# A change to a kernel

A Trainium2 kernel in raw Bass for eight cores. Each change is traced through the code before it is run; then its result is given, and at the end why.

## The inputs

From the reference program:

~~~python
D_MODEL = 1024
BATCH = 2
SEQ = 8192
DEPTH = 1
D_MIX = D_MODEL
CONF_WIDTH = D_MIX // 2
SCONV_WIDTH = D_MIX - CONF_WIDTH
CONF_KERNEL = 31
SCONV_KERNEL = 3
D_IN = 2 * CONF_WIDTH + 3 * SCONV_WIDTH
N_GROUPS = 4
EXPERTS_PER_GROUP = 4
N_EXPERTS = N_GROUPS * EXPERTS_PER_GROUP
TOP_K_IN_GROUP = 2
D_EXPERT = 256
D_PLE = 256
LN_EPS = 1e-5
ALPHA = (2.0 * DEPTH) ** 0.25
BETA = (8.0 * DEPTH) ** -0.25
def setup_inputs(seed: int = 0) -> dict:
    key = jax.random.key(seed)
    ks = jax.random.split(key, 32)
    f32 = jnp.float32
    nrm = lambda k, shape, s: jax.random.normal(k, shape, f32) * s
    L = DEPTH
    return {
        "x": nrm(ks[0], (BATCH, SEQ, D_MODEL), 1.0),
        "p": nrm(ks[1], (DEPTH, BATCH, SEQ, D_PLE), 1.0),
        "ln_in_g": 1.0 + nrm(ks[2], (D_MODEL,), 0.02),
        "ln_in_b": nrm(ks[3], (D_MODEL,), 0.02),
        "w_in": nrm(ks[4], (L, D_MODEL, D_IN), D_MODEL ** -0.5),
        "b_in": nrm(ks[5], (L, D_IN), 0.02),
        "conf_dw_w": nrm(ks[6], (L, CONF_KERNEL, CONF_WIDTH), CONF_KERNEL ** -0.5),
        "conf_dw_b": nrm(ks[7], (L, CONF_WIDTH), 0.02),
        "conf_ln_g": 1.0 + nrm(ks[8], (L, CONF_WIDTH), 0.02),
        "conf_ln_b": nrm(ks[9], (L, CONF_WIDTH), 0.02),
        "sc_w": nrm(ks[10], (L, SCONV_KERNEL, SCONV_WIDTH), SCONV_KERNEL ** -0.5),
        "sc_b": nrm(ks[11], (L, SCONV_WIDTH), 0.02),
        "w_out": nrm(ks[12], (L, D_MIX, D_MODEL), BETA * D_MIX ** -0.5),
        "b_out": nrm(ks[13], (L, D_MODEL), 0.02),
        "ln1_g": 1.0 + nrm(ks[14], (L, D_MODEL), 0.02),
        "ln1_b": nrm(ks[15], (L, D_MODEL), 0.02),
        "w_rg": nrm(ks[16], (L, D_MODEL, N_GROUPS), D_MODEL ** -0.5),
        "b_rg": nrm(ks[17], (L, N_GROUPS), 0.01),
        "w_re": nrm(ks[18], (L, D_MODEL, N_EXPERTS), D_MODEL ** -0.5),
        "b_re": nrm(ks[19], (L, N_EXPERTS), 0.01),
        "w_gate": nrm(ks[20], (L, N_EXPERTS, D_MODEL, D_EXPERT), D_MODEL ** -0.5),
        "w_up": nrm(ks[21], (L, N_EXPERTS, D_MODEL, D_EXPERT), D_MODEL ** -0.5),
        "w_down": nrm(ks[22], (L, N_EXPERTS, D_EXPERT, D_MODEL), BETA * D_EXPERT ** -0.5),
        "w_pg": nrm(ks[23], (L, D_MODEL, D_MODEL), D_MODEL ** -0.5),
        "b_pg": nrm(ks[24], (L, D_MODEL), 0.02),
        "w_pp": nrm(ks[25], (L, D_PLE, D_MODEL), BETA * D_PLE ** -0.5),
        "ln2_g": 1.0 + nrm(ks[26], (L, D_MODEL), 0.02),
        "ln2_b": nrm(ks[27], (L, D_MODEL), 0.02),
    }
~~~

## The kernel

This version passes the check below. Parts that the changes do not touch are left out, as marked.

~~~python
import contextlib
import numpy as np
import concourse.bass as bass
import concourse.mybir as mybir
from concourse.bass_utils import run_bass_kernel_spmd
F32 = mybir.dt.float32
I32 = mybir.dt.int32
BF16 = mybir.dt.bfloat16
AF = mybir.ActivationFunctionType
ALU = mybir.AluOpType
AX = mybir.AxisListType
NCORES = 8
SBUF0 = 16512
SBUF_SIZE = 212800
NT = 2048
HALO = 32
D = 1024
DIN = 2560
NE = 16
DE = 256
DPLE = 256
NSLOT = 128
NCLASS = 24
EPS = 1e-5
ALPHA = 2.0 ** 0.25
BIG = 1.0e30
PP_BIN = 0
PP_LNG = 20
PP_LNB = 28
PP_DWW = 36
PP_DWB = 160
PP_CLG = 164
PP_CLB = 168
PP_SCW = 172
PP_SCB = 184
PP_MASK = 188
PP_N = 189
R_LNIG, R_LNIB, R_L1G, R_L1B, R_L2G, R_L2B, R_BOUT, R_BPG, R_CDB = [i * 1024 for i in range(9)]
class SemBook:
    def __init__(self, nc, stack):
        self.nc = nc
        self.stack = stack
        self.by_name = {}
    def __call__(self, name):
        if name not in self.by_name:
            self.by_name[name] = self.nc.alloc_semaphore(name="s_" + name)
        return self.by_name[name]
class Turn:
    def __init__(self, sem):
        self.eng = None
        self.sem = sem
        self.n = 0
    def on(self, eng):
        self.eng = eng
        return self
    def step(self, ins):
        ins.then_inc(self.sem, 1)
        self.n += 1
    def sync(self):
        if self.n:
            self.eng.wait_ge(self.sem, self.n)
class Area:
    def __init__(self, nc, start, end):
        self.nc = nc
        self.at = SBUF0 + start
        self.end = SBUF0 + end
    def __call__(self, name, shape, dtype):
        size = 2 if dtype == BF16 else 4
        for n in shape[1:]:
            size *= n
        t = self.nc.alloc_sbuf_tensor_at(name, shape, dtype, offset=self.at)
        self.at += (size + 31) // 32 * 32
        assert self.at <= self.end, (name, self.at - SBUF0)
        return t
def build_nc():
    nc = bass.Bass("TRN2", target_bir_lowering=False)
    dt_in = lambda n, s: nc.dram_tensor(n, s, F32, kind="ExternalInput").ap()
# ... lines 78 to 95 left out
    out = nc.dram_tensor("out", [NT, D], F32, kind="ExternalOutput").ap()
    x1_dram = nc.dram_tensor("x1_spill", [NT, D], F32).ap()
    xh_dram = nc.dram_tensor("xh_spill", [NT + NSLOT, D], BF16).ap()
    y_dram = nc.dram_tensor("y_spill", [NT, D], F32).ap()
    g_dram = nc.dram_tensor("g_spill", [512, 4, 520], BF16).ap()
    flags_dram = nc.dram_tensor("flags_spill", [1, 16], I32).ap()
# ... lines 102 to 106 left out
    with contextlib.ExitStack() as st:
        sm = SemBook(nc, st)
        dve_in_order = Turn(sm("dve_in_order"))
        banks = [st.enter_context(nc.psum_tensor("pb%d" % i, [128, 512], F32)) for i in range(8)]
        def bkb(i):
            return banks[i][:].bitcast(BF16)
# ... lines 113 to 131 left out
        def ppc(c, n=1):
            return pps[:, c:c + n]
# ... lines 134 to 140 left out
        NRES = 5
        one = Area(nc, 116736, SBUF_SIZE)
# ... lines 143 to 156 left out
        G = one("G", [128, 16, 136], BF16)
# ... lines 158 to 198 left out
        JA = 20
# ... lines 200 to 203 left out
        hs = [slice(0, 512), slice(512, 1024)]
# ... lines 205 to 207 left out
        NSLOTS = 45
        def at_ct(p):
            return 8 * p + 8
        def at_out(g):
            return 8 * (g // 4) + 9 + g % 4
        def at_ln1(g):
            return 8 * (g // 4) + 13 + g % 4 if g < 12 else at_out(g) + 1
        def at_xt(g):
            return at_ln1(g) + 1
        def at_logit(g):
            return at_ln1(g) + 2
        def at_top(p):
            return (20, 28, 37, 40)[p]
        def tiles_at(k, slot_of, n=16):
            return [g for g in range(n) if slot_of(g) == k]
        def nproj(sl):
            return 2 if sl < 4 else 3
# ... lines 225 to 242 left out
        USE = {key: n for n, key in enumerate(use_order)}
        def bank_of(*key):
            return banks[USE[key] % 7]
        def free_sem(*key):
            return sm("bank_free%d" % (USE[key] % 7))
        def slab_cols(sl):
            return (sl * 256, 256) if sl < 4 else (1024 + (sl - 4) * 384, 384)
        def rows_of(dram, g, first=0):
            r0 = first + 512 * (g // 4)
            return dram[r0:r0 + 512, :].rearrange("(u q) d -> q u d", q=4)[g % 4]
# ... lines 253 to 256 left out
        def load_expert(eng, e_, part):
            wgu, wd = wslot[e_ % 12]
            if part == 0:
                eng.dma_start(out=wgu[:, :, 0:256], in_=w_gate[e_].rearrange("(dc p) f -> p dc f", p=128)).then_inc(
                    sm("w_exp%d" % (e_ % 12)), 16)
            elif part == 1:
                eng.dma_start(out=wgu[:, :, 256:512], in_=w_up[e_].rearrange("(dc p) f -> p dc f", p=128)).then_inc(
                    sm("w_exp%d" % (e_ % 12)), 16)
            else:
                eng.dma_start(out=wd[:], in_=w_down[e_].rearrange("(fc p) d -> p fc d", p=128)).then_inc(
                    sm("w_exp%d" % (e_ % 12)), 16)
        def mixer_sync(eng):
            def full(*key):
                eng.wait_ge(sm("bank_full"), USE[key] + 1)
# ... lines 271 to 336 left out
            def bank(*key):
                n = USE[key]
                if n >= 7:
                    eng.wait_ge(sm("bank_free%d" % (n % 7)), n // 7)
                return banks[n % 7]
            def transposes(tt):
                for j in range(4):
                    eng.wait_ge(sm("xcb_done"), 4 * tt + j + 1)
                for dc in range(8):
                    b = bank("x", tt, dc)[:].bitcast(BF16)
                    for j in range(4):
                        i_ = eng.transpose(b[:, j * 128:(j + 1) * 128], chunk(xcb[j], dc), idb[:])
                    i_.then_inc(sm("bank_full"), 1)
# ... lines 350 to 470 left out
        def mixer_scalar(eng):
            def full(*key):
                eng.wait_ge(sm("bank_full"), USE[key] + 1)
            def taps_of(j0, j1):
                for j in range(j0, j1):
                    i_ = eng.activation(wt_taps[:, :, j], wk[:], AF.Copy, bias=0.0, scale=mask32[:, j:j + 1])
                return i_
            def evacuate(tt):
                if tt >= 2:
                    full("pj", tt - 2, 7, 2)
                for dc in range(0, 8, 2 if tt == 0 else 1):
                    full("x", tt, dc)
                    i_ = eng.activation(xnT[tt % 2][:, dc, :], bank_of("x", tt, dc)[:].bitcast(BF16)[:, 0:512], AF.Identity,
                                        bias=ppc(PP_LNB + dc), scale=ppc(PP_LNG + dc))
                    i_.then_inc(free_sem("x", tt, dc), 1)
                    n = USE["x", tt, dc]
                    eng.wait_ge(sm("bank_free%d" % (n % 7)), n // 7 + 1)
                    eng.sem_inc(sm("xnT_done"), 1)
            eng.wait_ge(sm("xh_stats"), 1)
            eng.activation(rs_in[0:32, 16:17], mv_in[0:32, 16, 1:2], AF.Sqrt, bias=EPS, scale=1.0).then_inc(sm("xh_std"), 1)
            eng.wait_ge(sm("wk_in"), 32)
            taps_of(0, 4)
            eng.wait_ge(sm("x_stats"), 4)
            eng.activation(rs_in[:, 0:4], mv_in[:, 0:4, 1], AF.Sqrt, bias=EPS, scale=1.0).then_inc(sm("x_std"), 1)
            eng.wait_ge(sm("pps_in"), 16)
            full("xh")
# ... lines 497 to 503 left out
            for k in range(NSLOTS):
# ... lines 505 to 509 left out
                if tt < 4:
# ... lines 511 to 515 left out
                    if sl < 4:
                        eng.activation(sv[n % 3][:], bank_of("pj", tt, sl, 1)[:], AF.Sigmoid, bias=ppc(PP_BIN + 2 * i + 1),
                                       scale=1.0).then_inc(free_sem("pj", tt, sl, 1), 1)
                    else:
                        eng.activation(sv[n % 3][:], bank_of("pj", tt, sl, 1)[:], AF.Identity,
                                       bias=ppc(PP_BIN + 8 + 3 * i + 1), scale=1.0).then_inc(free_sem("pj", tt, sl, 1), 1)
                if tt == 0:
                    full("halo", sl)
                    if sl < 4:
                        if i >= 1:
                            eng.wait_ge(sm("glu_h1"), i)
                        eng.activation(htmp[0][:], bank_of("halo", sl)[:, 32:64], AF.Sigmoid, bias=ppc(PP_BIN + 2 * i + 1),
                                       scale=1.0).then_inc(sm("halo_sig"), 1)
                    else:
                        if i >= 1:
                            eng.wait_ge(sm("cv_h1"), i)
                        eng.activation(htmp[2][:], bank_of("halo", sl)[:, 32:64], AF.Identity, bias=ppc(PP_BIN + 8 + 3 * i + 1),
                                       scale=1.0).then_inc(sm("halo_v"), 1)
                for p in tiles_at(k, at_ct, 4):
                    if p >= 1:
                        full("o", 4 * p - 1, 1)
                    for i in range(4):
                        full("ct", p, i)
                        eng.activation(catA[:, i, :], bank_of("ct", p, i)[:], AF.Silu, bias=ppc(PP_CLB + i),
                                       scale=ppc(PP_CLG + i)).then_inc(free_sem("ct", p, i), 1)
                for p in tiles_at(k, at_top, 4):
                    eng.wait_ge(sm("dg_done"), p + 1)
                    eng.activation(exg[:], dg[:], AF.Exp, bias=0.0, scale=1.0).then_inc(sm("exg_done"), 1)
                    eng.wait_ge(sm("e21_in"), p + 1)
                    eng.activation(e21[:], e21[:], AF.Exp, bias=0.0, scale=1.0).then_inc(sm("e21_done"), 1)
                if sl == 5 and 1 <= tt <= 3:
                    g0 = 4 * (tt - 1)
                    eng.wait_ge(sm("mv1_done"), g0 + 4)
                    eng.activation(rs1[:, g0:g0 + 4], mv1[:, g0:g0 + 4, 1], AF.Sqrt, bias=EPS, scale=1.0).then_inc(sm("std1_done"), 4)
                for g in tiles_at(k, at_out):
                    if g >= 12:
                        eng.wait_ge(sm("mv1_done"), g + 1)
                        eng.activation(rs1[:, g:g + 1], mv1[:, g, 1:2], AF.Sqrt, bias=EPS, scale=1.0).then_inc(sm("std1_done"), 1)
                if sl == 5 and tt < 3:
                    g0 = 4 * (tt + 1)
                    eng.wait_ge(sm("x_stats"), g0 + 4)
                    eng.activation(rs_in[:, g0:g0 + 4], mv_in[:, g0:g0 + 4, 1], AF.Sqrt, bias=EPS, scale=1.0).then_inc(sm("x_std"), 1)
                if sl == 7 and tt < 4:
                    eng.wait_ge(sm("c_mv"), 4 * (tt + 1))
                    if tt >= 1:
                        eng.wait_ge(sm("c_norm"), 4 * tt)
                    eng.activation(crs[:], cmv[:, :, 1], AF.Sqrt, bias=EPS, scale=1.0).then_inc(sm("c_std"), 1)
                if sl == 7 and tt < 3:
                    evacuate(tt + 1)
# ... lines 565 to 575 left out
        def mixer_vector(eng):
            own = dve_in_order.on(eng)
            def seq(ins):
                own.step(ins)
                own.sync()
            def full(*key):
                eng.wait_ge(sm("bank_full"), USE[key] + 1)
            def freed(*key):
                n = USE[key]
                eng.wait_ge(sm("bank_free%d" % (n % 7)), n // 7 + 1)
            def x_stats(tt, j):
                g = tt * 4 + j
                eng.wait_ge(sm("rows_in%d" % j), 16 * (tt + 1))
                eng.bn_stats(sth[:, j, 0, :], xt4[:, j, 0:512])
                seq(eng.bn_stats(sth[:, j, 1, :], xt4[:, j, 512:1024]))
                eng.bn_aggr(mv_in[:, g, :], sth[:, j, :, :]).then_inc(sm("x_stats"), 1)
            def x_norm(tt):
                g0 = tt * 4
                eng.wait_ge(sm("x_std"), tt + 1)
                seq(eng.reciprocal(rs_in[:, g0:g0 + 4], rs_in[:, g0:g0 + 4]))
                for j in range(4):
                    g = g0 + j
                    eng.tensor_scalar(xcb[j], two(xt4[:, j, :]), mv_in[:, g, 0:1], rs_in[:, g:g + 1],
                                      ALU.subtract, ALU.mult).then_inc(sm("xcb_done"), 1)
            def taps(o, cv_, w, t_):
                return eng.scalar_tensor_tensor(o, cv_, ppc(w), t_, ALU.mult, ALU.add)
# ... lines 602 to 604 left out
            seq(eng.bn_stats(sth[0:32, 4, 1, :], xth[:, 512:1024]))
            eng.bn_aggr(mv_in[0:32, 16, :], sth[0:32, 4, :, :]).then_inc(sm("xh_stats"), 1)
            for j in range(4):
                x_stats(0, j)
# ... lines 609 to 615 left out
            for dc in range(1, 8, 2):
# ... lines 617 to 619 left out
                eng.tensor_scalar(xnT[0][:, dc, :], bank_of("x", 0, dc)[:].bitcast(BF16)[:, 0:512], ppc(PP_LNG + dc),
                                  ppc(PP_LNB + dc), ALU.mult, ALU.add).then_inc(free_sem("x", 0, dc), 1)
                freed("x", 0, dc)
                eng.sem_inc(sm("xnT_odd"), 1)
# ... lines 624 to 628 left out
            for k in range(NSLOTS):
# ... lines 630 to 641 left out
                if tt < 4 and sl < 4:
# ... lines 643 to 648 left out
                    eng.scalar_tensor_tensor(gl[n % 2][:, :, 8:136], quad(bank_of("pj", tt, sl, 0)[:]), ppc(PP_BIN + 2 * i),
                                             quad(sv[k % 3][:]), ALU.add, ALU.mult).then_inc(free_sem("pj", tt, sl, 0), 1)
                    freed("pj", tt, sl, 0)
                    eng.sem_inc(sm("sv_done"), 1)
                    if tt > 0:
                        eng.sem_inc(sm("glu_done"), 1)
                    else:
                        eng.wait_ge(sm("halo_sig"), i + 1)
                        eng.scalar_tensor_tensor(htmp[1][:], bank_of("halo", sl)[:, 0:32], ppc(PP_BIN + 2 * i), htmp[0][:],
                                                 ALU.add, ALU.mult).then_inc(free_sem("halo", sl), 1)
                        freed("halo", sl)
                        eng.sem_inc(sm("glu_h1"), 1)
# ... lines 661 to 663 left out
                if tt < 4 and sl >= 4:
# ... lines 665 to 670 left out
                    eng.scalar_tensor_tensor(cv[:, i % 2, :, 1:129], quad(bank_of("pj", tt, sl, 0)[:]), ppc(cb_),
                                             quad(sv[k % 3][:]), ALU.add, ALU.mult).then_inc(free_sem("pj", tt, sl, 0), 1)
                    freed("pj", tt, sl, 0)
                    eng.sem_inc(sm("sv_done"), 1)
# ... lines 675 to 698 left out
                if tt < 4 and sl in (5, 6):
                    for i in (2 * (sl - 5), 2 * (sl - 5) + 1):
# ... lines 701 to 705 left out
                        eng.tensor_tensor(cvo[:, :, 128 * i:128 * i + 128].rearrange("p s (r j) -> p r s j", r=4),
                                          bank_of("cv", tt, i)[:].rearrange("p (r s j) -> p r s j", r=4, s=4),
                                          bc_cb[:, 128 * i:128 * i + 128].rearrange("p (r j) -> p r j", r=4).unsqueeze(2).to_broadcast(
                                              [128, 4, 4, 32]), ALU.add).then_inc(free_sem("cv", tt, i), 1)
                    if sl == 6:
                        for i in range(4):
# ... lines 712 to 720 left out
                if k == 7:
                    eng.wait_ge(sm("b_const_in"), 176)
                    for part in (0, 32):
                        seq(eng.scalar_tensor_tensor(brow_f[part:part + 1, :], brow_f2[part:part + 1, :], ALPHA,
                                                     brow_f[part:part + 1, :], ALU.mult, ALU.add))
                        seq(eng.tensor_copy(brow_hl[part:part + 1, :], brow_f[part:part + 1, :]))
                    eng.tensor_tensor(brow_hl[32:33, :], brow_f[32:33, :], brow_hl[32:33, :], ALU.subtract).then_inc(
                        sm("brow_done"), 1)
                    eng.tensor_copy(tri_b[:], tri_f[:]).then_inc(sm("tri_done"), 1)
# ... lines 730 to 734 left out
                for g in tiles_at(k, at_out):
                    own.sync()
                    for h in range(2):
                        full("o", g, h)
                        eng.scalar_tensor_tensor(res[g % NRES][:, hs[h]], res[g % NRES][:, hs[h]], rs_in[:, g:g + 1],
                                                 bank_of("o", g, h)[:], ALU.mult, ALU.add).then_inc(free_sem("o", g, h), 1)
                    freed("o", g, 0)
                    eng.bn_stats(st1[:, g % 4, 0, :], res[g % NRES][:, 0:512])
                    freed("o", g, 1)
                    seq(eng.bn_stats(st1[:, g % 4, 1, :], res[g % NRES][:, 512:1024]))
                    eng.bn_aggr(mv1[:, g, :], st1[:, g % 4, :, :]).then_inc(sm("mv1_done"), 1)
                for g in tiles_at(k, at_ln1):
                    r_ = res[g % NRES]
# ... lines 748 to 754 left out
                    seq(eng.scalar_tensor_tensor(r_[:], r_[:], mv1[:, g, 0:1], bc_g1[:], ALU.subtract, ALU.mult))
                    eng.scalar_tensor_tensor(r_[:], r_[:], rs1[:, g:g + 1], bc_b1[:], ALU.mult, ALU.add).then_inc(
                        sm("x1_done"), 1)
                if tt < 3 and sl < 4:
# ... lines 759 to 761 left out
                for p in tiles_at(k, at_top, 4):
                    lgG = lg[p % 2][:, :, 0:4]
                    lgE4 = lg[p % 2][:, :, 4:20].rearrange("p a (g e) -> p a g e", g=4)
                    seq(eng.tensor_reduce(gmax[:], lgG, AX.X, ALU.max))
                    eng.tensor_tensor(dg[:], lgG, bc4(gmax), ALU.subtract).then_inc(sm("dg_done"), 1)
                    seq(eng.tensor_tensor(eq[:], lgG, bc4(gmax), ALU.is_equal))
                    seq(eng.tensor_tensor(eq[:], eq[:], prio, ALU.mult))
# ... lines 769 to 778 left out
                    seq(eng.tensor_reduce(m2_[:], le[:], AX.X, ALU.max))
                    eng.tensor_tensor(e21[:], m2_[:], m1[:], ALU.subtract).then_inc(sm("e21_in"), 1)
                    seq(eng.tensor_tensor(eq[:], le[:], bc4(m2_), ALU.is_equal))
                    seq(eng.tensor_tensor(eq[:], eq[:], prio, ALU.mult))
# ... lines 783 to 860 left out
            def full(*key):
                eng.wait_ge(sm("bank_full"), USE[key] + 1)
            def load_slab(s):
                c0, ncol = slab_cols(s % 8)
                if s >= 3:
                    b_ = s - 3
                    full("pj", b_ // 8, b_ % 8, nproj(b_ % 8) - 1)
                    if b_ < 8:
                        full("halo", b_)
                eng.dma_start(out=wslab[s % 3][:, :, 0:ncol], in_=w_in_v[:, :, c0:c0 + ncol]).then_inc(
                    sm("w_in%d" % (s % 3)), 16)
# ... lines 872 to 908 left out
        NYB = 3
# ... lines 910 to 912 left out
        PAIRS = [(a, b) for a in range(4) for b in range(a + 1, 4)]
        def expert_of(u):
            return 4 * (u // 12) + PAIRS[(u // 2) % 6][u % 2]
        def y_banks(i):
            return banks[4 + 2 * (i % 2)], banks[5 + 2 * (i % 2)]
        OV_PE, OV_ACT, OV_DVE = 13, 6, 9
        FB_PE, FB_ACT, FB_DVE = 49, 18, 33
        def load_flags(eng, name):
            eng.wait_ge(sm("flags_out"), 16)
            r = eng.alloc_register("fl_" + name)
            eng.reg_load(r, flags_dram[0:1, 0:1])
            return eng.snap(r)
        def experts_tensor(eng):
            def x_tr(i):
                eng.wait_ge(sm("xg_in%d" % (i % 4)), 16 * (i // 4 + 1))
                if i >= 1:
                    eng.wait_ge(sm("xT_done"), i)
                for dc in range(8):
                    i_ = eng.transpose(bkb(0)[:, dc * 128:(dc + 1) * 128], xg[i % 4][:, dc * 128:(dc + 1) * 128], idb[:])
                i_.then_inc(sm("xg_tr"), 1)
            def gate_up(u):
                e_ = expert_of(u)
                eng.wait_ge(sm("w_exp%d" % (e_ % 12)), 48 * (e_ // 12 + 1))
                eng.wait_ge(sm("xT_done"), u // 2 + 1)
                if u >= 2:
                    eng.wait_ge(sm("hid_done"), u - 1)
                if u >= 12 and u % 12 < 2:
                    eng.wait_ge(sm("ov_dve"), OV_DVE * (u // 12))
                for dc in range(8):
                    i_ = eng.matmul(banks[1 + u % 2][:, :], xT[(u // 2) % 2][:, dc, :], wslot[e_ % 12][0][:, dc, :],
                                    start=dc == 0, stop=dc == 7)
                i_.then_inc(sm("gu_done"), 1)
            def h_tr(u):
                eng.wait_ge(sm("hid_done"), u + 1)
                if u >= 1:
                    eng.wait_ge(sm("hT_done"), u)
                for fc in range(2):
                    i_ = eng.transpose(bkb(3)[:, fc * 128:(fc + 1) * 128], hid[u % 2][:, fc * 128:(fc + 1) * 128], idb[:])
                i_.then_inc(sm("h_tr"), 1)
# ... lines 952 to 968 left out
                def ov_gate_up(k):
                    e_ = 4 * g + k
                    if k >= 2:
                        eng.wait_ge(sm("ov_dve"), OV_DVE * g + 2 * (k - 2) + 1)
                    for dc in range(8):
                        i_ = eng.matmul(banks[1 + k % 2][:, :], xTo[:, dc, :], wslot[e_ % 12][0][:, dc, :], start=dc == 0, stop=dc == 7)
                    i_.then_inc(sm("ov_pe"), 1)
# ... lines 976 to 1063 left out
        def experts_scalar(eng):
            def x_copy(i):
                eng.wait_ge(sm("xg_tr"), i + 1)
                if i >= 2:
                    eng.wait_ge(sm("gu_done"), 2 * i - 2)
                eng.copy(xT[i % 2][:], bkb(0).rearrange("p (c t) -> p c t", c=8)).then_inc(sm("xT_done"), 1)
            def y_copy(i):
                eng.wait_ge(sm("down_done"), 2 * i + 2)
                if i >= NYB:
                    eng.wait_ge(sm("y_out%d" % (i % NYB)), 16 * (i // NYB))
                eng.copy(yb[i % NYB][:, 0:512], y_banks(i)[0][:]).then_inc(sm("y0_done"), 1)
# ... lines 1075 to 1077 left out
            for g in range(4):
                for i in range(6 * g, 6 * g + 6):
                    for u in (2 * i, 2 * i + 1):
                        eng.wait_ge(sm("gu_done"), u + 1)
                        if u >= 2:
                            eng.wait_ge(sm("hid_done"), u - 1)
                        eng.activation(sg[u % 2][:], banks[1 + u % 2][:, 0:256], AF.Silu, bias=0.0, scale=1.0).then_inc(
                            sm("silu_done"), 1)
                        if u % 2 == 0 and i + 1 < 6 * g + 6:
# ... lines 1087 to 1094 left out
                with eng.If(((flags >> g) & 1) != 0):
# ... lines 1096 to 1098 left out
                    for k in range(4):
# ... lines 1100 to 1102 left out
                        else:
                            eng.wait_ge(sm("ov_dve"), OV_DVE * g + 2 * (k - 2) + 1)
                        eng.activation(sg[k % 2][:], banks[1 + k % 2][:, 0:256], AF.Silu, bias=0.0, scale=1.0).then_inc(sm("ov_act"), 1)
                    eng.wait_ge(sm("ov_pe"), n + 13)
                    if g >= 1:
# ... lines 1108 to 1112 left out
            with eng.If(((flags >> 4) & 1) != 0):
                eng.wait_ge(sm("yo_out"), 64)
                for s in range(16):
# ... lines 1116 to 1118 left out
                    for e_ in range(NE):
                        eng.wait_ge(sm("fb_pe"), n + 3 * e_ + 2)
                        if e_ >= 1 or s >= 1:
                            eng.wait_ge(sm("fb_dve"), FB_DVE * s + 2 * e_ - 1)
                        eng.activation(sg[0][:], banks[1][:, 0:256], AF.Silu, bias=0.0, scale=1.0).then_inc(sm("fb_act"), 1)
                    eng.wait_ge(sm("fb_pe"), n + FB_PE)
                    eng.wait_ge(sm("fb_dve"), FB_DVE * (s + 1))
# ... lines 1126 to 1129 left out
            def h_copy(u):
                eng.wait_ge(sm("h_tr"), u + 1)
                if u >= 2:
                    eng.wait_ge(sm("down_done"), u - 1)
                eng.tensor_copy(hT[u % 2][:], bkb(3)[:, 0:256].rearrange("p (c t) -> p c t", c=2)).then_inc(sm("hT_done"), 1)
            def y_copy(i):
                eng.wait_ge(sm("down_done"), 2 * i + 2)
                if i >= NYB:
                    eng.wait_ge(sm("y_out%d" % (i % NYB)), 16 * (i // NYB))
                eng.tensor_copy(yb[i % NYB][:, 512:1024], y_banks(i)[1][:]).then_inc(sm("y1_done"), 1)
# ... lines 1140 to 1196 left out
        def experts_gpsimd(eng):
            def gather(i):
                if i >= 4:
                    eng.wait_ge(sm("xg_tr"), i - 3)
                eng.indirect_dma_start(out=xg[i % 4][:, :], out_offset=None, in_=xh_dram[:, :],
                                       in_offset=bass.IndirectOffsetOnAxis(ap=idx[:, i:i + 1], axis=0)).then_inc(
                                           sm("xg_in%d" % (i % 4)), 16)
            def gather_over(g):
                if g >= 1:
                    eng.wait_ge(sm("ov_pe"), OV_PE * g)
                eng.indirect_dma_start(out=xgo[:, :], out_offset=None, in_=xh_dram[:, :],
                                       in_offset=bass.IndirectOffsetOnAxis(ap=idx[:, 24 + g:25 + g], axis=0)).then_inc(
                                           sm("xgo_in"), 16)
            def scatter(i):
                eng.wait_ge(sm("y0_done"), i + 1)
                eng.wait_ge(sm("y1_done"), i + 1)
                eng.indirect_dma_start(out=y_dram[:, :], out_offset=bass.IndirectOffsetOnAxis(ap=idx[:, i:i + 1], axis=0),
                                       in_=yb[i % NYB][:, :], in_offset=None, bounds_check=NT - 1,
                                       oob_is_err=False).then_inc(sm("y_out%d" % (i % NYB)), 16)
            def scatter_over(g):
                eng.wait_ge(sm("ov_act"), OV_ACT * (g + 1))
                eng.wait_ge(sm("ov_dve"), OV_DVE * (g + 1))
                eng.indirect_dma_start(out=y_dram[:, :],
                                       out_offset=bass.IndirectOffsetOnAxis(ap=idx[:, 24 + g:25 + g], axis=0),
                                       in_=ybo[:, :], in_offset=None, bounds_check=NT - 1, oob_is_err=False).then_inc(sm("yo_out"), 16)
            eng.wait_ge(sm("zrow_out"), 16)
            for r_ in range(2):
                eng.wait_ge(sm("xh_out%d" % r_), 16 * 8)
            eng.wait_ge(sm("bank_full"), USE["counts",] + 1)
            eng.wait_ge(sm("idx_done"), 1)
# ... lines 1227 to 1230 left out
            for r_ in range(NRES):
                eng.wait_ge(sm("x1_out%d" % r_), 16 * (4 if r_ == 0 else 3))
            eng.wait_ge(sm("ybo_zero"), 1)
            for i in range(24):
# ... lines 1235 to 1248 left out
                if i == 15:
                    eng.dma_start(out=wpp[:], in_=w_pp_v).then_inc(sm("wpp_in"), 16)
                if i + 4 < 24:
                    gather(i + 4)
                if c == 1 and g >= 1:
                    scatter_over(g - 1)
                    gather_over(g)
                if i >= 1:
                    scatter(i - 1)
            scatter(23)
            scatter_over(3)
            for r_ in range(NYB):
                eng.wait_ge(sm("y_out%d" % r_), 128)
            eng.wait_ge(sm("yo_out"), 64)
            flags = load_flags(eng, "pool")
            with eng.If(((flags >> 4) & 1) != 0):
                eng.wait_ge(sm("ov_pe"), OV_PE * 4)
                def load_again(n):
                    e_ = n % 16
                    wgu, wd = wslot[n % 2]
                    if n >= 2:
                        eng.wait_ge(sm("fb_pe"), FB_PE * ((n - 2) // 16) + 3 * ((n - 2) % 16) + 4)
                    eng.dma_start(out=wgu[:, :, 0:256], in_=w_gate[e_].rearrange("(dc p) f -> p dc f", p=128)).then_inc(
                        sm("fb_w%d" % (n % 2)), 16)
                    eng.dma_start(out=wgu[:, :, 256:512], in_=w_up[e_].rearrange("(dc p) f -> p dc f", p=128)).then_inc(
                        sm("fb_w%d" % (n % 2)), 16)
                    eng.dma_start(out=wd[:], in_=w_down[e_].rearrange("(fc p) d -> p fc d", p=128)).then_inc(
                        sm("fb_w%d" % (n % 2)), 16)
                for s in range(16):
                    if s >= 1:
                        eng.wait_ge(sm("fb_pe"), FB_PE * (s - 1) + 1)
                    eng.dma_start(out=xgo[:], in_=rows_of(xh_dram, s)).then_inc(sm("fb_x"), 16)
                    for e_ in range(NE):
                        load_again(16 * s + e_)
                    eng.wait_ge(sm("fb_act"), FB_ACT * (s + 1))
                    eng.wait_ge(sm("fb_dve"), FB_DVE * (s + 1))
                    eng.dma_start(out=rows_of(y_dram, s), in_=ybo[:]).then_inc(sm("fb_out"), 16)
                eng.wait_ge(sm("fb_out"), 256)
            eng.sem_inc(sm("y_final"), 1)
        early = Area(nc, 79872, 129024)
        p16 = early("p16", [128, 16, DPLE], BF16)
        wpp = early("wpp", [128, 2, D], BF16)
        bc_g2 = early("bc_g2", [128, 1024], F32)
        bc_b2 = early("bc_b2", [128, 1024], F32)
        pT = early("pT", [128, 16, 2, 128], BF16)
        NX1 = NRES
        x1r = [early("x1r%d" % i, [128, 1024], F32) for i in range(NX1)]
        NPP = 12
        pp_ = Area(nc, 129024, 178176)
        ppv = [pp_("ppv%d" % i, [128, 1024], F32) for i in range(NPP)]
        NYR = 12
        yin = Area(nc, 12288, 61440)
        yr = [yin("yr%d" % i, [128, 1024], F32) for i in range(NYR)]
        late = Area(nc, 178176, SBUF_SIZE)
        N3 = 3
        rb = [late("rb%d" % i, [128, 1024], BF16) for i in range(N3)]
        rT = [late("rT%d" % i, [128, 8, 128], BF16) for i in range(N3)]
        gt = [late("gt%d" % i, [128, 1024], F32) for i in range(2)]
        st2 = late("st2", [128, 16, 2, 6], F32)
        mv2 = late("mv2", [128, 16, 2], F32)
        rs2 = late("rs2", [128, 16], F32)
        TURNS = 16 + 11
        def tile_of(turn, late_):
            g = turn - late_
            return g if 0 <= g < 16 else None
        R_, RB, TR, RT, MM, GP, STD2, OB = 1, 2, 3, 4, 5, 6, 6, 10
        def pp_bank(u):
            return banks[u % 6] if u < 2 * NPP else banks[4 + u % 2]
        def last_sync(eng):
            eng.wait_ge(sm("down_done"), 24)
            eng.wait_ge(sm("ov_pe"), OV_PE * 2)
            eng.dma_start(out=bc_g2[:], in_=rows[:, R_L2G:R_L2G + 1024].partition_broadcast(128)).then_inc(sm("c_const_in"), 16)
            eng.dma_start(out=bc_b2[:], in_=rows[:, R_L2B:R_L2B + 1024].partition_broadcast(128)).then_inc(sm("c_const_in"), 16)
            for r_ in range(NRES):
                eng.wait_ge(sm("x1_out%d" % r_), 16 * (4 if r_ == 0 else 3))
            for g in range(NX1):
                eng.dma_start(out=x1r[g][:, :], in_=x1_dram[g * 128:(g + 1) * 128, :]).then_inc(sm("res_in%d" % g), 16)
            eng.wait_ge(sm("y_final"), 1)
            for turn in range(TURNS):
                g = tile_of(turn, 0)
                if g is not None:
                    gr = slice(g * 128, (g + 1) * 128)
                    if g >= NYR:
                        eng.wait_ge(sm("out_done%d" % (g - NYR)), 16)
                    if g >= 4:
                        eng.wait_ge(sm("r_done"), g - 3)
                    eng.dma_start(out=yr[g % NYR][:, :], in_=y_dram[gr, :]).then_inc(sm("rows_in%d" % (g % 4)), 16)
                    if g >= NX1:
                        eng.wait_ge(sm("r_done"), g - NX1 + 1)
                        eng.dma_start(out=x1r[g % NX1][:, :], in_=x1_dram[gr, :]).then_inc(sm("res_in%d" % (g % NX1)), 16)
                g = tile_of(turn, OB)
                if g is not None:
                    eng.wait_ge(sm("ob_done"), g + 1)
                    eng.dma_start(out=out[g * 128:(g + 1) * 128, :], in_=yr[g % NYR][:, :]).then_inc(
                        sm("out_done%d" % min(g, 4)), 16)
            for k in range(5):
                eng.wait_ge(sm("out_done%d" % k), 16 if k < 4 else 192)
        def last_tensor(eng):
            def p_times(u):
                g, h = divmod(u, 2)
                if 6 <= u < 2 * NPP:
                    eng.wait_ge(sm("pp_even" if u % 2 == 0 else "pp_odd"), u // 2 - 2)
                if u == 2 * NPP:
                    eng.wait_ge(sm("pp_even"), NPP)
                    eng.wait_ge(sm("pp_odd"), NPP)
# ... lines 1354 to 1375 left out
            for turn in range(TURNS):
# ... lines 1377 to 1385 left out
                if g is not None:
# ... lines 1387 to 1390 left out
                    for h in range(2):
# ... lines 1392 to 1394 left out
                        for dc in range(8):
                            eng.matmul(b[:, :], rT[g % N3][:, dc, :], wob[:, dc, hs[h]], start=dc == 0, stop=False)
                        eng.matmul(b[:, :], ones_b[0:1, :], brow_b[0:1, hs[h]], start=False, stop=True).then_inc(
                            sm("rg_done"), 1)
                g = tile_of(turn, GP)
                if g is not None and g < 16 - NPP:
                    p_times(2 * (g + NPP))
                    p_times(2 * (g + NPP) + 1)
        def last_scalar(eng):
            for u in range(0, 2 * NPP, 2):
                eng.wait_ge(sm("pp_mm"), u + 1)
                eng.copy(ppv[u // 2][:, hs[0]], pp_bank(u)[:]).then_inc(sm("pp_even"), 1)
            for turn in range(TURNS):
                g = tile_of(turn, RB)
                if g is not None:
                    eng.wait_ge(sm("r_done"), g + 1)
                    if g >= N3:
                        eng.wait_ge(sm("r_tr"), g - N3 + 1)
                    eng.copy(rb[g % N3][:], yr[g % NYR][:]).then_inc(sm("rb_done"), 1)
                g = tile_of(turn, RT)
                if g is not None:
                    eng.wait_ge(sm("r_tr"), g + 1)
                    if g >= N3:
                        eng.wait_ge(sm("rg_done"), 2 * (g - N3) + 2)
                    eng.copy(rT[g % N3][:], bkb(6 + g % 2).rearrange("p (c t) -> p c t", c=8)).then_inc(sm("rT_done"), 1)
                g = tile_of(turn, MM)
                if g is not None:
                    for h in range(2):
                        eng.wait_ge(sm("rg_done"), 2 * g + h + 1)
                        if g >= 2:
                            eng.wait_ge(sm("gp_done"), 2 * (g - 2) + h + 1)
                            eng.wait_ge(sm("add_done"), 2 * (g - 2) + h + 1)
                        eng.activation(gt[g % 2][:, hs[h]], banks[2 * (g % 2) + h][:], AF.Sigmoid, bias=0.0, scale=1.0).then_inc(
                            sm("gate_done"), 1)
                g = tile_of(turn, GP)
                if g is not None and g < 16 - NPP:
                    for h in range(2):
                        u = 2 * (g + NPP) + h
                        eng.wait_ge(sm("pp_mm"), u + 1)
                        eng.wait_ge(sm("gp_done"), 2 * g + h + 1)
                        eng.copy(ppv[g][:, hs[h]], pp_bank(u)[:]).then_inc(sm("pp_late"), 1)
                g = tile_of(turn, STD2)
                if g is not None and g % 4 == 3:
                    eng.wait_ge(sm("mv2_done"), g + 1)
                    eng.activation(rs2[:, g - 3:g + 1], mv2[:, g - 3:g + 1, 1], AF.Sqrt, bias=EPS, scale=1.0).then_inc(sm("std2_done"), 1)
        def last_vector(eng):
            own = dve_in_order.on(eng)
            for q in range(4):
                eng.wait_ge(sm("p_tr"), q + 1)
                eng.tensor_copy(pT[:, 4 * q:4 * q + 4, :, :].rearrange("p g c t -> p (g c t)"), bkb(6 + q % 2)[:, :]).then_inc(sm("pT_done"), 1)
            for u in range(1, 2 * NPP, 2):
                eng.wait_ge(sm("pp_mm"), u + 1)
                eng.tensor_copy(ppv[u // 2][:, hs[1]], pp_bank(u)[:]).then_inc(sm("pp_odd"), 1)
            eng.wait_ge(sm("c_const_in"), 32)
            for turn in range(TURNS):
                g = tile_of(turn, R_)
                if g is not None:
                    r_ = yr[g % NYR]
                    eng.wait_ge(sm("res_in%d" % (g % NX1)), 16 * (g // NX1 + (5 if g % NX1 == 0 else 4)))
                    eng.wait_ge(sm("rows_in%d" % (g % 4)), 64 + 16 * (g // 4 + 1))
                    eng.scalar_tensor_tensor(r_[:], x1r[g % NX1][:], ALPHA, r_[:], ALU.mult, ALU.add).then_inc(sm("r_done"), 1)
                g = tile_of(turn, GP)
                if g is not None:
                    r_ = yr[g % NYR]
                    for h in range(2):
                        eng.wait_ge(sm("gate_done"), 2 * g + h + 1)
                        if g < NPP:
                            eng.wait_ge(sm("pp_even" if h == 0 else "pp_odd"), g + 1)
                        else:
                            eng.wait_ge(sm("pp_late"), 2 * (g - NPP) + h + 1)
                        eng.tensor_tensor(gt[g % 2][:, hs[h]], gt[g % 2][:, hs[h]], ppv[g % NPP][:, hs[h]], ALU.mult).then_inc(
                            sm("gp_done"), 1)
                    eng.wait_ge(sm("rb_done"), g + 1)
                    for h in range(2):
                        eng.wait_ge(sm("gp_done"), 2 * g + h + 1)
                        eng.tensor_tensor(r_[:, hs[h]], r_[:, hs[h]], gt[g % 2][:, hs[h]], ALU.add).then_inc(sm("add_done"), 1)
                    for h in range(2):
                        eng.wait_ge(sm("add_done"), 2 * g + h + 1)
                        i_ = eng.bn_stats(st2[:, g, h, :], r_[:, hs[h]])
                    own.step(i_)
                    own.sync()
                    eng.bn_aggr(mv2[:, g, :], st2[:, g, :, :]).then_inc(sm("mv2_done"), 1)
                g = tile_of(turn, OB)
                if g is not None:
                    r_ = yr[g % NYR]
                    if g % 4 == 0:
                        eng.wait_ge(sm("std2_done"), g // 4 + 1)
                        own.step(eng.reciprocal(rs2[:, g:g + 4], rs2[:, g:g + 4]))
                        own.sync()
                    own.step(eng.scalar_tensor_tensor(r_[:], r_[:], mv2[:, g, 0:1], bc_g2[:], ALU.subtract, ALU.mult))
                    own.sync()
                    eng.scalar_tensor_tensor(r_[:], r_[:], rs2[:, g:g + 1], bc_b2[:], ALU.mult, ALU.add).then_inc(sm("ob_done"), 1)
        with nc.Block() as block:
            @block.sync
            def _(eng):
                mixer_sync(eng)
                last_sync(eng)
            @block.tensor
            def _(eng):
                mixer_tensor(eng)
                experts_tensor(eng)
                last_tensor(eng)
            @block.scalar
            def _(eng):
                mixer_scalar(eng)
                experts_scalar(eng)
                last_scalar(eng)
            @block.vector
            def _(eng):
                mixer_vector(eng)
                experts_vector(eng)
                last_vector(eng)
            @block.gpsimd
            def _(eng):
                mixer_gpsimd(eng)
                experts_gpsimd(eng)
    return nc
_NC_CACHE = {}
def _prep_inputs(inp):
    f = lambda a: np.ascontiguousarray(np.asarray(a, dtype=np.float32))
    x = f(inp["x"])
    p = f(inp["p"])[0]
    w_in = f(inp["w_in"])[0]
    b_in = f(inp["b_in"])[0]
    perm = []
    for i in range(4):
        perm += list(range(i * 128, (i + 1) * 128)) + list(range(512 + i * 128, 512 + (i + 1) * 128))
    for i in range(4):
        perm += list(range(1536 + i * 128, 1536 + (i + 1) * 128))
        perm += list(range(2048 + i * 128, 2048 + (i + 1) * 128))
        perm += list(range(1024 + i * 128, 1024 + (i + 1) * 128))
# ... lines 1526 to 1550 left out
    shared = {
# ... lines 1552 to 1556 left out
        "wrow": wrow.reshape(128, 576), "mask": np.tile(np.eye(32, dtype=np.float32), (4, 1)),
# ... lines 1558 to 1579 left out
def kernel(**inputs):
    if "nc" not in _NC_CACHE:
        _NC_CACHE["nc"] = build_nc()
    nc = _NC_CACHE["nc"]
    maps = _prep_inputs(inputs)
    res = run_bass_kernel_spmd(nc, maps, core_ids=list(range(NCORES)))
    outs = [np.asarray(r["out"], dtype=np.float32) for r in res.results]
    full = np.stack(outs, axis=0).reshape(2, 4 * NT, D)
    return full
~~~

## The check

Each version is built for the chip and then run in the instruction-level simulator with its race detector on. The run must end, and the outputs must be finite and agree with the reference within bounds. A version can fail by a data race, a semaphore race, a deadlock, NaN or inf, wrong values, a read of memory that it has not written, or a refusal by the build. The simulator fills memory that was never written with NaN and refuses most reads of bytes that still belong to an earlier tile. The race detector takes semaphore waits and drains, with what follows from them, as order. Queue order serves between TensorE's matmuls and transposes, except in the row-tile case below; on another engine it does not order a compute instruction's write after an earlier compute instruction's read, whatever the distance. It also counts as data races, when nothing orders them, two engines on one PSUM bank and 32-partition quadrant, reads included; two matmuls from different row tiles of one tiling mode into one bank and quadrant; and two Pool instructions in which different Q7 cores both read or both write the same 16 partitions, the cores being counted from each operand's start partition. A wait on an engine's compute instruction covers its earlier compute instructions. Most reads of SBUF or PSUM bytes last written under another tensor's name are refused, padding included.

## Change 1, to the kernel above

~~~diff
--- before.py
+++ after.py
@@ -1285,6 +1285,9 @@
                     eng.dma_start(out=rows_of(y_dram, s), in_=ybo[:]).then_inc(sm("fb_out"), 16)
                 eng.wait_ge(sm("fb_out"), 256)
             eng.sem_inc(sm("y_final"), 1)
+            for g in range(16):
+                eng.wait_ge(sm("sq_done"), 2 * g + 2)
+                eng.tensor_scalar(rs2[:, g:g + 1], var2[:, g:g + 1], EPS, -0.5, ALU.add, ALU.pow).then_inc(sm("rs2_done"), 1)
         early = Area(nc, 79872, 129024)
         p16 = early("p16", [128, 16, DPLE], BF16)
         wpp = early("wpp", [128, 2, D], BF16)
@@ -1304,14 +1307,17 @@
         rb = [late("rb%d" % i, [128, 1024], BF16) for i in range(N3)]
         rT = [late("rT%d" % i, [128, 8, 128], BF16) for i in range(N3)]
         gt = [late("gt%d" % i, [128, 1024], F32) for i in range(2)]
-        st2 = late("st2", [128, 16, 2, 6], F32)
-        mv2 = late("mv2", [128, 16, 2], F32)
+        sq = late("sq", [128, 1024], BF16)
+        sum2 = late("sum2", [128, 16], F32)
+        nm2 = late("nm2", [128, 16], F32)
+        nm32 = late("nm32", [128, 16], F32)
+        var2 = late("var2", [128, 16], F32)
         rs2 = late("rs2", [128, 16], F32)
-        TURNS = 16 + 11
+        TURNS = 16 + 9
         def tile_of(turn, late_):
             g = turn - late_
             return g if 0 <= g < 16 else None
-        R_, RB, TR, RT, MM, GP, STD2, OB = 1, 2, 3, 4, 5, 6, 6, 10
+        R_, RB, TR, RT, MM, GP, SUM, NM, SQ, OB = 1, 2, 3, 4, 5, 6, 6, 7, 7, 8
         def pp_bank(u):
             return banks[u % 6] if u < 2 * NPP else banks[4 + u % 2]
         def last_sync(eng):
@@ -1433,10 +1439,19 @@
                         eng.wait_ge(sm("pp_mm"), u + 1)
                         eng.wait_ge(sm("gp_done"), 2 * g + h + 1)
                         eng.copy(ppv[g][:, hs[h]], pp_bank(u)[:]).then_inc(sm("pp_late"), 1)
-                g = tile_of(turn, STD2)
-                if g is not None and g % 4 == 3:
-                    eng.wait_ge(sm("mv2_done"), g + 1)
-                    eng.activation(rs2[:, g - 3:g + 1], mv2[:, g - 3:g + 1, 1], AF.Sqrt, bias=EPS, scale=1.0).then_inc(sm("std2_done"), 1)
+                g = tile_of(turn, SUM)
+                if g is not None:
+                    eng.wait_ge(sm("add_done"), 2 * g + 2)
+                    if g >= 1:
+                        eng.wait_ge(sm("sq_done"), 2 * g)
+                    eng.activation(sq[:], yr[g % NYR][:], AF.Identity, bias=0.0, scale=1.0, accum_out=sum2[:, g:g + 1]).then_inc(
+                        sm("sq_done"), 1)
+                g = tile_of(turn, SQ)
+                if g is not None:
+                    eng.wait_ge(sm("nm_done"), g + 1)
+                    eng.wait_ge(sm("sq_done"), 2 * g + 1)
+                    eng.activation(sq[:], yr[g % NYR][:], AF.Square, bias=nm32[:, g:g + 1], scale=2.0 ** -5,
+                                   accum_out=var2[:, g:g + 1]).then_inc(sm("sq_done"), 1)
         def last_vector(eng):
             own = dve_in_order.on(eng)
             for q in range(4):
@@ -1468,21 +1483,18 @@
                     for h in range(2):
                         eng.wait_ge(sm("gp_done"), 2 * g + h + 1)
                         eng.tensor_tensor(r_[:, hs[h]], r_[:, hs[h]], gt[g % 2][:, hs[h]], ALU.add).then_inc(sm("add_done"), 1)
-                    for h in range(2):
-                        eng.wait_ge(sm("add_done"), 2 * g + h + 1)
-                        i_ = eng.bn_stats(st2[:, g, h, :], r_[:, hs[h]])
-                    own.step(i_)
-                    own.sync()
-                    eng.bn_aggr(mv2[:, g, :], st2[:, g, :, :]).then_inc(sm("mv2_done"), 1)
+                g = tile_of(turn, NM)
+                if g is not None:
+                    eng.wait_ge(sm("sq_done"), 2 * g + 1)
+                    eng.tensor_scalar(nm2[:, g:g + 1], sum2[:, g:g + 1], -1.0 / 1024, None, ALU.mult)
+                    eng.tensor_scalar(nm32[:, g:g + 1], sum2[:, g:g + 1], -1.0 / 32768, None, ALU.mult).then_inc(sm("nm_done"), 1)
                 g = tile_of(turn, OB)
                 if g is not None:
                     r_ = yr[g % NYR]
-                    if g % 4 == 0:
-                        eng.wait_ge(sm("std2_done"), g // 4 + 1)
-                        own.step(eng.reciprocal(rs2[:, g:g + 4], rs2[:, g:g + 4]))
-                        own.sync()
-                    own.step(eng.scalar_tensor_tensor(r_[:], r_[:], mv2[:, g, 0:1], bc_g2[:], ALU.subtract, ALU.mult))
+                    eng.wait_ge(sm("sq_done"), 2 * g + 2)
+                    own.step(eng.scalar_tensor_tensor(r_[:], r_[:], nm2[:, g:g + 1], bc_g2[:], ALU.add, ALU.mult))
                     own.sync()
+                    eng.wait_ge(sm("rs2_done"), g + 1)
                     eng.scalar_tensor_tensor(r_[:], r_[:], rs2[:, g:g + 1], bc_b2[:], ALU.mult, ALU.add).then_inc(sm("ob_done"), 1)
         with nc.Block() as block:
             @block.sync
~~~

### Trace

1. The diff, in order.
- `experts_gpsimd` tail: after `y_final`, sixteen Pool `tensor_scalar` instructions read `var2` and write `rs2`. They wait on `sq_done` and increment `rs2_done`.
- `late` area: `st2` and `mv2` go; `sq`, `sum2`, `nm2`, `nm32` and `var2` come; `rs2` stays.
- `TURNS` goes from 27 to 25. `STD2` is replaced by `SUM`=6, `NM`=7 and `SQ`=7, and `OB` moves from 10 to 8.
- `last_scalar`: the Sqrt block goes. A SUM block (Identity with `accum_out`) and, after it, a SQ block (Square with `accum_out`) are added, both incrementing `sq_done`.
- `last_vector`: `bn_stats`/`bn_aggr` go. An NM block is added, and OB takes `nm2` and `rs2` with new waits and no reciprocal.

2. Space in `late`, which spans 178176 to 212800, that is 34624 bytes. `rb` takes 3 x 2048 = 6144, `rT` 6144 and `gt` 8192, in all 20480. `sq` adds 2048, and five `[128, 16]` F32 tensors add 5 x 64 = 320. The total is 22848, about 11 KiB under the end.

3. Names and scope. `rs2` and `var2` are used textually before their `late(...)` lines, but inside the function `experts_gpsimd`, which is called only in the `nc.Block()` at the end. The names are bound by then. First writers are present for every new tensor: `sum2` and `sq` by SUM, `nm2` and `nm32` by NM, `var2` by SQ, `rs2` by Pool.

4. Turn range. With `TURNS` = 25 the last turn is 24, and `OB` = 8 gives tile 24 - 8 = 16 - 0, which `tile_of` turns into None; tile 15 falls in turn 23. `last_sync` uses the same `OB`, so all sixteen stores are issued. No tile is lost.

5. Arithmetic. `nm2` = -sum/1024 is the negative mean, and `nm32` = -sum/32768 is the negative mean divided by 32. Square of (x/32 - mean/32), summed over 1024 columns, is sum of (x - mean)^2 / 1024, the variance. Pool then takes (var + EPS)^-0.5. OB computes (r + nm2) * g2, then * rs2 + b2. The formula is the same layer norm. The unused full output `sq` is BF16, but the accumulators are F32 columns, and the Trainium skill says that the accumulator output sums fp32 results.

6. Operand legality. The Pool operands `var2` and `rs2` are in SBUF, so the ban on Pool touching PSUM is not met. Each Q7 core works on its own 16 partitions for both operands. Whether Pool has `ALU.pow` is something the Trainium skill does not say; nothing printed refuses it.

7. The removed waits. OB used to wait for `std2_done` every fourth tile and to order its reciprocal with `own.sync()`. Now it waits `sq_done` >= 2g+2 before overwriting `r_`, and `rs2_done` >= g+1 before reading `rs2`. The former also follows `nm_done`, since SQ(g) waits for it, so `nm2` is ordered. The read of `yr` by SUM and SQ precedes the overwrite provided that the count 2g+2 really means SQ(g). That depends on the order in which ScalarE issues its increments.

8. Does ScalarE issue them in that order? The intended numbering is: SUM(g) raises `sq_done` to 2g+1 and SQ(g) to 2g+2. NM waits for 2g+1, SQ for 2g+1, SUM for 2g, Pool and OB for 2g+2. All of these require the sequence SUM(0), SQ(0), SUM(1), SQ(1).

9. First trips on ScalarE.
- Turn 6: `tile_of(6, SUM)` is 0. It waits `add_done` >= 2, which DVE supplies in its GP(0), itself needing `gate_done` 1 and 2 from turn 5 and `rb_done` 1 from turn 2. The `if g >= 1` wait is skipped. SUM(0) completes and `sq_done` becomes 1. `tile_of(6, SQ)` is -1, so None.
- Turn 7: MM(2) issues `gate_done` 5 and 6, and the late `ppv` copy for GP tile 1 needs `gp_done`, which DVE gives. Then `tile_of(7, SUM)` is 1, and the block comes first in the code. It waits `add_done` >= 4, which DVE's GP(1) reaches, and then `eng.wait_ge(sm("sq_done"), 2 * g)` with g = 1, that is 2.

10. Who can raise `sq_done` from 1 to 2 at that point? The printed increments are SUM's and SQ's, both on ScalarE. The next SUM is behind this very wait. SQ(0), the other candidate, belongs to turn 7 too (`tile_of(7, SQ)` = 0), but its block stands after the SUM block in the loop body. ScalarE takes its instructions in strict queue order, as the Trainium skill states for its queue, so SQ(0) cannot pass the wait.

11. Could another engine break the standstill? DVE in turn 7 runs GP(1) and then NM(0), which waits `sq_done` >= 1 and passes, giving `nm_done` = 1. That satisfies SQ(0)'s first wait, but SQ(0) has not been reached. Pool waits `sq_done` >= 2 and OB(0) in turn 8 waits 2 as well, while NM(1) ahead of it in the same turn waits 3. SP waits `ob_done` >= 1. None of them increments `sq_done`. Left-out regions, such as the partly hidden `mixer_scalar`, `experts_scalar` and `last_tensor`, print no use of this name.

12. A middle trip confirms that this is structural: in turn 10, SUM(4) would need 8, while increments issued ahead of it would be SUM(0..3) and SQ(0..2), that is 7. The last SUM, tile 15 in turn 21, needs 30 with 15 + 14 = 29 ahead of it. The count is always one short, because SQ(g-1) sits behind SUM(g) in the same turn.

13. Ranking. The one-short wait holds on every schedule, at ScalarE's turn 7, and no data value affects it. A build refusal over Pool's `pow` would come earlier but has no printed support. Any semaphore ambiguity or race in later tiles lies behind a point that is never passed. The forecast is that ScalarE stops at SUM(1) with `sq_done` at 1, and DVE, Pool and SP then stop waiting on it, so the run does not end.

Verdict before the run: it deadlocks (chance of passing: 3 in 100).

### Result

The version was refused by the build.

~~~text
AssertionError: tensor_scalar on nc.gpsimd: op0=add and op1=pow must each be one of bypass, add, subtract, mult, max, min, is_equal, is_gt, is_ge, is_le, is_lt, the Pool engine's TENSOR_SCALAR op set (neuron-cc: NCC_IXCG966 "Instruction engine check failed (Pool)"; a bit-vector op pair is a Vector-engine-only form there, NCC_IBIR766). not_equal and the bit-vector ops run on nc.vector.tensor_scalar; divide, pow, mod and abs_max on neither engine's tensor_scalar
  line 1594, in kernel: _NC_CACHE["nc"] = build_nc()
  line 1519, in build_nc: @block.gpsimd
  line 1522, in _: experts_gpsimd(eng)
  line 1290, in experts_gpsimd: eng.tensor_scalar(rs2[:, g:g + 1], var2[:, g:g + 1], EPS, -0.5, ALU.add, ALU.pow).then_inc(sm("rs2_done"), 1)
~~~

## Trying a fix

The build refuses `tensor_scalar` on `nc.gpsimd` at line 1290, in `experts_gpsimd`: `op0=add` is in the Pool set, `op1=pow` is not. The change's new loop passes `ALU.add, ALU.pow` with `EPS, -0.5`. The message excludes `pow` from the Vector form too, so moving the line to DVE is no cure. A repair needs another inverse root: ScalarE's `Sqrt` with `bias=EPS`, then DVE's `reciprocal`, the pair the kernel used before. No other printed line uses `ALU.pow`. Behind this stands the deadlock of steps 9 to 12, whose deciding steps hold: SUM(g) waits for `2 * g` while SQ(g-1) stands behind it in the same turn. SQ must come first. The square root belongs after SQ, behind its count `2 * g + 2`, because it reads `var2`.

~~~diff
--- before.py
+++ after.py
@@ -1286,7 +1286,4 @@
                 eng.wait_ge(sm("fb_out"), 256)
             eng.sem_inc(sm("y_final"), 1)
-            for g in range(16):
-                eng.wait_ge(sm("sq_done"), 2 * g + 2)
-                eng.tensor_scalar(rs2[:, g:g + 1], var2[:, g:g + 1], EPS, -0.5, ALU.add, ALU.pow).then_inc(sm("rs2_done"), 1)
         early = Area(nc, 79872, 129024)
         p16 = early("p16", [128, 16, DPLE], BF16)
@@ -1440,4 +1437,12 @@
                         eng.wait_ge(sm("gp_done"), 2 * g + h + 1)
                         eng.copy(ppv[g][:, hs[h]], pp_bank(u)[:]).then_inc(sm("pp_late"), 1)
+                g = tile_of(turn, SQ)
+                if g is not None:
+                    eng.wait_ge(sm("nm_done"), g + 1)
+                    eng.wait_ge(sm("sq_done"), 2 * g + 1)
+                    eng.activation(sq[:], yr[g % NYR][:], AF.Square, bias=nm32[:, g:g + 1], scale=2.0 ** -5,
+                                   accum_out=var2[:, g:g + 1]).then_inc(sm("sq_done"), 1)
+                    eng.wait_ge(sm("sq_done"), 2 * g + 2)
+                    eng.activation(rs2[:, g:g + 1], var2[:, g:g + 1], AF.Sqrt, bias=EPS, scale=1.0).then_inc(sm("rs2_done"), 1)
                 g = tile_of(turn, SUM)
                 if g is not None:
@@ -1447,10 +1452,4 @@
                     eng.activation(sq[:], yr[g % NYR][:], AF.Identity, bias=0.0, scale=1.0, accum_out=sum2[:, g:g + 1]).then_inc(
                         sm("sq_done"), 1)
-                g = tile_of(turn, SQ)
-                if g is not None:
-                    eng.wait_ge(sm("nm_done"), g + 1)
-                    eng.wait_ge(sm("sq_done"), 2 * g + 1)
-                    eng.activation(sq[:], yr[g % NYR][:], AF.Square, bias=nm32[:, g:g + 1], scale=2.0 ** -5,
-                                   accum_out=var2[:, g:g + 1]).then_inc(sm("sq_done"), 1)
         def last_vector(eng):
             own = dve_in_order.on(eng)
@@ -1496,4 +1495,6 @@
                     own.sync()
                     eng.wait_ge(sm("rs2_done"), g + 1)
+                    own.step(eng.reciprocal(rs2[:, g:g + 1], rs2[:, g:g + 1]))
+                    own.sync()
                     eng.scalar_tensor_tensor(r_[:], r_[:], rs2[:, g:g + 1], bc_b2[:], ALU.mult, ALU.add).then_inc(sm("ob_done"), 1)
         with nc.Block() as block:
~~~

No `pow` is left. With SQ first, SUM(g) finds exactly `2 * g`: SUM(0) in turn 6, then SQ(0) and SUM(1) in turn 7. NM(0) needs only SUM(0), and NM(1) in turn 8 needs SUM(1), so DVE and ScalarE cannot wait in a circle. `rs2` passes from `Sqrt` to `reciprocal` behind `rs2_done`, and `own.sync()` orders its last read. Space is unchanged. The main remaining risk is how `accum_out` behaves in the run. Chance of passing: 86 in 100.

The patched version passed the check.

The run confirms that the build accepts the patched lines and that the check passes, on the simulator and not on a chip. The patch cures the fault for the check. It gives up the Pool's share of the change: `Sqrt` returns to ScalarE and `reciprocal` to DVE, now once per tile. That the old block order deadlocks was not run alone, so the swap is supported by the counts only.

## Why change 1 failed

The deciding rule comes from the build's message: both ops of a `tensor_scalar` must belong to the set of the engine that it is issued on, and the refusal falls while the block is emitted, before any semaphore counts. Before the change `AF.Sqrt` and `eng.reciprocal` formed the inverse root, and no printed `tensor_scalar` used `pow`.

On a chip. The build refuses this version, so no program exists and nothing reaches a chip.

The trace in hindsight. Step 6 went wrong. It reached the deciding instruction and closed with "nothing printed refuses it", so the absence of a printed rule was taken as permission. The printed code held a warning: the other printed `tensor_scalar` lines stand on VectorE with subtract, mult and add, and the kernel forms its inverse roots by `AF.Sqrt` and `eng.reciprocal`. The message gives the exact op set. Step 13 named the refusal as the earlier failure and then set it aside; its forecast that ScalarE stops at SUM(1) did not come about, because the build ended before any engine ran.

Steps 9 to 12 recount correctly and remained useful: without their block order mended, removing `pow` alone would by the printed counts have left SUM(1) waiting. The patched version has SQ before SUM and passed. The verdict had the failure right and its kind wrong.

To carry over. When a change puts a `tensor_scalar` on the Pool engine or on VectorE, check each of its two ops against that engine's op set before tracing semaphores; pow is in neither engine's set for this instruction.
